# A change to a kernel

A Trainium2 kernel in Tile. Each change is traced through the code before it is run; then its result is given, and at the end why.

## The inputs

From the reference program:

~~~python
D_MODEL = 2048
BATCH = 1
SEQ = 512
DEPTH = 1
D_MIX = D_MODEL
POOL_WIDTH = D_MIX // 2
SSM_WIDTH = D_MIX - POOL_WIDTH
POOL_WINDOWS = (2, 4, 8, 16)
N_POOL_GROUPS = len(POOL_WINDOWS)
POOL_GROUP = POOL_WIDTH // N_POOL_GROUPS
SSM_GROUP = 16
N_SSM_GROUPS = SSM_WIDTH // SSM_GROUP
SSM_STATE = 64
PLE_DIM = 256
EPS = 1e-6
DT_MIN = 1e-3
DT_MAX = 1e-1
A_RE_MAX = -1e-4
HEAD_DIM = 128
N_HEADS_TOTAL = D_MODEL // HEAD_DIM
N_HEADS_A = N_HEADS_TOTAL // 2
N_HEADS_B = N_HEADS_TOTAL - N_HEADS_A
DIFF_QK_DIM = HEAD_DIM // 2
WIDTH_A = N_HEADS_A * HEAD_DIM
WIDTH_B = N_HEADS_B * HEAD_DIM
MIX_WIDTH = WIDTH_A + WIDTH_B
IN_PROJ_WIDTH = 3 * WIDTH_A + 3 * WIDTH_B
DILATED_PATTERNS = ((128, 1), (512, 4), (2048, 16))
D_FF = -(-8 * D_MODEL // (3 * 256)) * 256
ROPE_THETA = 10000.0
RMS_EPS = 1e-6
Q_BLOCK = 128
_drawn_inputs = setup_inputs
def setup_inputs(seed=0):
    out = dict(first_inputs(seed))
    for name, value in second_inputs(seed + 1).items():
        if name != "x":
            out[name + "_2"] = value
    return out
def setup_inputs(seed=0):
    import zlib
    import numpy as np
    out = dict(_drawn_inputs(seed))
    spreads = {}
    factors = {'norm_gain': 5.49,
     'pool_scale': 8.0,
     'a_re': 64.0,
     'a_im': 41.984,
     'log_dt': 42.064,
     'b_re': 59.024,
     'b_im': 59.128,
     'c_re': 59.432,
     'c_im': 58.4,
     'final_gain': 2.741,
     'g_pre_attn_2': 3.83,
     'g_out_a_2': 22.126,
     'lambda_k1_2': 4.821,
     'lambda_q2_2': 64.0,
     'lambda_k2_2': 64.0,
     'g_subln_b_2': 24.564,
     'g_post_attn_2': 10.019,
     'g_pre_ffn_2': 2.985,
     'g_post_ffn_2': 11.849,
     'w_ple_gate': 2.99}
    for name, (base, spread) in spreads.items():
        noise = np.random.default_rng([zlib.crc32(name.encode()), seed]).standard_normal(out[name].shape)
        drawn = base * np.exp(spread * noise) if base else spread * noise
        out[name] = __import__('jax').numpy.asarray(drawn.astype(out[name].dtype))
    for name, factor in factors.items():
        out[name] = (out[name] * factor).astype(out[name].dtype)
    return out
~~~

## The kernel

This version passes the check below. Parts that the changes do not touch are left out, as marked.

~~~python
import math
from contextlib import ExitStack
import numpy as np
import concourse.bass as bass
import concourse.tile as tile
from concourse import mybir
from concourse.masks import make_identity
F32 = mybir.dt.float32
F32R = mybir.dt.float32r
I32 = mybir.dt.int32
AF = mybir.ActivationFunctionType
ALU = mybir.AluOpType
MUL, ADD, SUB, MAX = ALU.mult, ALU.add, ALU.subtract, ALU.max
P = 128
S = 512
D = 2048
KT = D // P
# ... lines 18 to 28 left out
class Kernel:
# ... lines 30 to 33 left out
        self.wp = pool("wp", bufs=1)
        self.t4p = pool("t4p", bufs=30)
        self.t2p = pool("t2p", bufs=8)
# ... lines 37 to 40 left out
        self.auxp = pool("auxp", bufs=3, space=bass.MemoryType.PSUM)
# ... lines 42 to 46 left out
    def make_plan(self):
# ... lines 48 to 50 left out
        add = lambda segs, k0=0, nk=KT: groups.append((segs, range(k0, k0 + nk, self.KP)))
        self.paired = []
        for c0 in (2048, 0, 1024, 3072):
            for g in range(2):
                add([(win, c0 + g * S, S)])
        wg = m("w_glu")
        for q in range(4):
            add([(wg, q * 256, 256), (wg, 1024 + q * 256, 256)], 0, 8)
        wp = self.a["w_pool"].rearrange("o g c d -> (o g) c d")
        for q in range(2):
            add([(wp[2 * q], 0, 256), (wp[2 * q + 1], 0, 256)], 0, 2)
        for g in range(4):
            add([(m("w_out"), g * S, S)])
        for g in range(4):
            add([(m("w_ple"), g * S, S)], 0, 2)
            add([(m("w_ple_gate"), g * S, S)])
        for g in (2, 3):
            add([(m("w_ple_gate"), g * S, S)])
        for n, (kind, b) in enumerate(self.BATCHES):
            if n == 3:
                add([(w2, 2048 + b * S, S)])
                for c in (b * S, b * S + 256):
                    add([(w2, c, 256), (w2, 1024 + c, 256)])
                continue
            for c in (0, 1024, 0, 1024, 2048)[2 * (n > 0):]:
                c += 3072 if kind == "b" else 0
                half = [(w2, c + b * 256, 256), (w2, c + 512 + b * 256, 256)]
                if c in (3072, 4096):
                    self.paired.append(half)
                add(half if c in (3072, 4096) else [(w2, c + b * S, S)])
        order = [b * 4 + h + (8 if kind == "b" else 0) for kind, b in self.BATCHES for h in range(0, 4, 2)]
        for g in (0, 1, 2, 3, 2, 3):
            for k in order:
                add([(m("w_out_2"), g * S, S)], k, 2)
        g2, u2, d2 = m("w_gate_2"), m("w_up_2"), m("w_down_2")
        for n in (0, 1, 0, 1, *range(2, self.NS)):
            add([(g2, n * 256, 256), (u2, n * 256, 256)])
        for n in range(self.NS, self.NU):
            groups.append((((g2, n * 256), (u2, n * 256)), range(-8, 0)))
        for q in range(4):
            groups.append(([(d2, q * S, S)], self.down_order(q)))
        self.pieces = [(segs, k) for segs, ks in groups for k in ks]
        self.at = self.loaded = self.halved = 0
        self.raw, self.wts = {}, {}
# ... lines 95 to 97 left out
    KP = 2
    BATCHES = (("b", 0), ("b", 1), ("a", 0), ("a", 1))
    def side(self, steps, ticks, least=1):
        steps = list(steps)
        self.sides.append([steps, max(len(steps) / ticks, least), 0])
        return self.sides[-1]
# ... lines 104 to 112 left out
    def finish(self, s):
        for f in s[0]:
            if f is not None:
                f()
        s[0] = []
    @staticmethod
    def steps(g, n):
        def rest():
            for _ in g:
                pass
        return [lambda: next(g, None)] * (n - 1) + [rest]
    def name(self, s):
        self.n += 1
        return f"{s}_{self.n}"
    def pair(self, s):
        return self.t4p.tile([P, 2, S], F32R, tag="t4", name=self.name(s))
    def t4(self, s, shape, dt=F32):
        return self.t4p.tile(shape, dt, tag="t4", name=self.name(s))
    def t2(self, s, shape=(P, S)):
        return self.t2p.tile(list(shape), F32, tag="t2", name=self.name(s))
# ... lines 133 to 139 left out
        return self.auxp.tile([P, S], F32, tag="aux", name=self.name(s))
    def row(self, s):
        return self.rowp.tile([P, S], F32, tag="row", name=self.name(s))
    def dram(self, s, shape):
        return self.dp.tile(list(shape), F32, tag=s, name=s)
# ... lines 145 to 151 left out
    def stt(self, o, x, s, y, op0, op1):
        self.nc.vector.scalar_tensor_tensor(o, x, s, y, op0=op0, op1=op1)
# ... lines 154 to 158 left out
    def prefetch(self, nload, nsplit):
        while self.loaded < min(nload, len(self.pieces)):
            self.load()
# ... lines 162 to 164 left out
    def load(self):
        nc, KP = self.nc, self.KP
        segs, k0 = self.pieces[self.loaded]
        raw = self.wp.tile([P, KP, S], F32, tag="raw", bufs=4, name=self.name("raw"))
        o = 0
        if k0 < 0:
            v = raw.rearrange("p w (b c) -> p w b c", b=4)
            for i, (w, c0) in enumerate(segs):
                rows = lambda k: slice(k * P, k * P + P)
                nc.sync.dma_start(v[:, i, 0:2], w[rows(k0 + 8), c0:c0 + 256].rearrange("p (b c) -> p b c", b=2))
                nc.sync.dma_start(v[:, i, 3], w[rows(k0 + 16), c0:c0 + P])
                nc.sync.dma_start(v[:, i, 2], w[rows(k0 + 16), c0 + P:c0 + 256])
        else:
            for w, c0, n in segs:
                for k in self.parts(self.loaded):
                    nc.sync.dma_start(raw[:, k, o:o + n], w[(k0 + k.start) * P:(k0 + k.stop) * P, c0:c0 + n]
                                      .rearrange("(a p) n -> p a n", p=P))
                o += n
        self.raw[self.loaded] = raw
        self.loaded += 1
    def halve_steps(self):
        nc, KP, n = self.nc, self.KP, self.halved
        raw, k0 = self.raw.pop(n), self.pieces[n][1]
        self.halved += 1
        if n < len(self.pieces) - 1:
            hi = self.wp.tile([P, KP, S], F32R, tag="whi", bufs=3, name=self.name("whi"))
# ... lines 191 to 195 left out
        def plain():
            for k in self.parts(n):
                h, l, r = hi[:, k], lo[:, k], raw[:, k]
                if n < 2 * KT // KP:
# ... lines 200 to 230 left out
    def piece(self):
        self.prefetch(self.at + 6, self.at + 3)
        self.at += 1
        return self.wts.pop(self.at - 1)
    def gemm(self, x, tok=False, ps=None, half=None, hook=None):
        nc = self.nc
        nk = len(x)
        ps = ps or [self.mm() for _ in range(2 if tok and half is not None else 4)]
        cs = slice(0, S) if half is None else slice(half * 256, half * 256 + 256)
        def dot(i, k, a, hi, lo):
            c = slice(i * P, i * P + P)
            for j, (wt, xi) in enumerate(((hi, 0), (hi, 1), (lo, 0))):
# ... lines 243 to 262 left out
    def rsqrt(self, v, n):
# ... lines 264 to 266 left out
        for _ in range(3):
# ... lines 268 to 275 left out
    def rsq(self, ss, n, scale=1.0 / D):
# ... lines 277 to 284 left out
    def trig(self, sn, cs, ang, shape, tag):
# ... lines 286 to 289 left out
        self.stt(r, t, -C1, ang, MUL, ADD)
        self.stt(r, t, -C2, r, MUL, ADD)
        self.stt(r, t, -C3, r, MUL, ADD)
        self.ts(r, r, PI_LO, ALU.min, -PI_LO, MAX)
        self.act(sn, r, AF.Sin)
        self.stt(t, r, -1.0, r, MUL, MAX)
        self.act(cs, t, AF.Sin, scale=-1.0, bias=self.halfpi[:shape[0]])
    def exp(self, o, x, shape, tag):
        n, r, p = (self.t2(f"{tag}{q}", shape) for q in "nrp")
        b = self.t2p.tile(list(shape), I32, tag="t2", name=self.name(tag))
# ... lines 300 to 302 left out
        self.stt(r, n, -0.693359375, x, MUL, ADD)
        self.stt(r, n, 0.693359375 - math.log(2), r, MUL, ADD)
        self.ts(r, r, -0.5, MAX, 0.5, ALU.min)
        self.ts(p, r, 1.0 / 5040, MUL)
        for f in (720, 120, 24, 6, 2, 1):
            self.stt(p, p, 1.0 / f, r, ADD, MUL)
# ... lines 309 to 311 left out
    def setup(self):
# ... lines 313 to 319 left out
        vecs = self.const("vecs", [P, sum(n for _, n in VECS)])
# ... lines 321 to 326 left out
    def load_x(self):
        self.xt = []
        for k in range(0, KT, 2):
            t = self.t4("x", [P, 2, S])
# ... lines 331 to 335 left out
        self.X = [None] * KT
    def scale_x(self, k):
        raw, g = self.xt[k], self.cols["norm_gain"][:, k:k + 1]
        pr = self.X[k] = self.pair("X")
        self.act(pr[:, 0, :], raw, AF.Identity, scale=g)
        self.stt(pr[:, 1, :], raw, g, pr[:, 0, :].bitcast(F32), MUL, SUB)
# ... lines 342 to 352 left out
    def ssm_scalars(self):
        nc, a, c = self.nc, self.a, self.const
        G = 64
        w = self.t4("ssw", [P, 14, G])
        are, aim, dt, lam, mag, ang, sn, cs, den, nre, t = (w[:, i, :] for i in range(11))
# ... lines 358 to 392 left out
        tmp = self.t4("sstmp", [P, 2, 4, G])
# ... lines 394 to 413 left out
    def ssm_tables(self):
        nc, a, q = self.nc, self.a, self.q
        G, N, CH = 64, 64, 16
        b1, b2 = self.t4("b1", [P, G, CH]), self.t4("b2", [P, G, CH])
# ... lines 418 to 428 left out
        self.bb1, self.bb2 = self.t4("bb1", [P, G, CH]), self.t4("bb2", [P, G, CH])
        t = self.t4("bbt", [P, G, CH])
# ... lines 431 to 440 left out
        self.dsk = self.t4("dsk", [P, 8, 2, 16])
# ... lines 442 to 446 left out
    def c_table(self, which):
        d = self.t4("d", [P, 64, 16])
# ... lines 449 to 453 left out
    def powers(self, dst, i0, gs, m1, m2):
        ng = gs.stop - gs.start
        shp = [P, ng, 8, 16]
        tmp = self.t4("pwt", shp)
# ... lines 458 to 462 left out
    def ssm_in_steps(self, h):
# ... lines 464 to 467 left out
        st = [dict() for _ in range(4)]
        gs = [slice(h * 32 + j * 8, h * 32 + j * 8 + 8) for j in range(4)]
        def pw(j):
            st[j]["pw"] = self.t4("pw", [P, 8, 8, 16])
            self.powers(st[j]["pw"], 1, gs[j], self.bb1, self.bb2)
        def wb(j, g4):
            if g4 == 0:
                st[j]["wb"] = self.t4("wb", [P, 8, P])
# ... lines 476 to 480 left out
        def uu(j):
            if h == 0:
                self.U[j] = self.t4("U", [P, 2, 8, 64])
# ... lines 484 to 494 left out
        steps = [lambda: pw(0)]
        for j in range(4):
            steps += [lambda j=j: (uu(j), wb(j, 0)), lambda j=j: wb(j, 1)]
            if j < 3:
                steps.append(lambda j=j: pw(j + 1))
            steps.append(lambda j=j: xx(j))
        return steps
# ... lines 502 to 512 left out
    def ssm_out_steps(self):
        nc = self.nc
        self.g = [None] * 8
        st = {}
        def init():
            self.d2 = self.c_table(1)
            self.kd = self.dram("kd", [8, P, 2, 256])
            z = self.t4("z", [P, 8, P])
            nc.gpsimd.memset(z, 0.0)
            for h in range(2):
                nc.gpsimd.dma_start(self.kd[:, :, h, P:].rearrange("n p e -> p n e"), z)
            m, d = self.t2("dm", [P, 16]), self.dsk.rearrange("p n h c -> p (n h) c")
            self.tt(m, self.quads[:, :16], self.quads[:, 16:], ADD)
            self.tt(d, d, m[:, None, :].to_broadcast([P, 16, 16]), MUL)
        def tab(n):
            o = st["o", n] = self.t4("O", [P, 2, 4, 8, 16])
            for h in range(2):
                self.powers(o[:, h], 0, slice(h * 32 + n * 4, h * 32 + n * 4 + 4), self.d1, self.d2)
        def kk(n):
            ps = self.aux("kk")
            bb = self.bb1.rearrange("p g c -> p (g c)")
            for h in range(2):
                for lag0 in range(2):
                    for q in range(4):
                        g = h * 32 + n * 4 + q
                        x = self.d1[:, g, :] if lag0 else st["o", n][:, h, q, 1:8].rearrange("p i c -> p (i c)")
                        c = slice(h * P + 112, h * P + P) if lag0 else slice(h * P, h * P + 112)
                        w = min(g, 62) * 16
                        nc.tensor.matmul(ps[q * 32:q * 32 + 32, c], bb[:, w:w + 32], x, start=True, stop=True)
            e = self.t2("e", [P, 2, P])
            nc.scalar.copy(e, ps[:, :256].rearrange("p (h e) -> p h e", h=2))
            self.tt(e[:, :, 112:], e[:, :, 112:], self.dsk[:, n], ADD)
            nc.gpsimd.dma_start(self.kd[n, :, :, :P], e)
            T = st["T", n] = self.t4("T", [P, 8, P])
            kd = self.kd[n]
            for i in range(8):
                h, q = divmod(i, 4)
                row = q * 32 + (16 if h * 32 + n * 4 + q == 63 else 0)
                (nc.sync if h else nc.gpsimd).dma_start(
                    T[:, i, :], bass.AP(tensor=kd.tensor, offset=kd.offset + h * 256 + row * 512,
                                        ap=[[16, 8], [512, 16], [1, P]]))
        def sx(j):
            st["yv", j] = self.t4("yv", [P, 8, P])
            for h in range(2):
                sx = st["sx", j, h] = self.t2("sx", [P, 8, 64])
                nc.vector.memset(sx[:, :, 0], 0.0)
                for r in range(2):
                    nc.scalar.copy(sx[r * 64:r * 64 + 64, :, 1:64],
                                   self.XS[h * 64:h * 64 + 64, 0:63, r, j * 8:j * 8 + 8].rearrange("p k g -> p g k"))
        def mm(j, g4):
            T, o = st.pop(("T", 2 * j + g4)), st.pop(("o", 2 * j + g4))
            ps = self.aux("mm")
            for gg in range(4):
                g = g4 * 4 + gg
                out = [ps[h * 64:h * 64 + 64, gg * P:(gg + 1) * P] for h in range(2)]
                for h in range(2):
                    nc.tensor.matmul(out[h], self.U[j][:, h, g, :], T[:, h * 4 + gg, :], start=True, stop=False)
                for h in range(2):
                    nc.tensor.matmul(out[h], st["sx", j, h][:, g, :], o[:, h, gg].rearrange("p i c -> p (i c)"),
                                     start=False, stop=True)
            nc.scalar.copy(st["yv", j][:, :, g4 * 64:(g4 + 1) * 64].rearrange("p i (g c) -> p g i c", g=4),
                           ps.rearrange("p (g i c) -> p g i c", g=4, i=8))
        def fin(j, s2):
            if s2 == 0:
                st["gt", j] = self.t4("g", [P, 2, S])
            gt = [st["gt", j][:, h] for h in range(2)]
            ps = self.aux("fin")
            for b in range(4):
                nc.tensor.transpose(ps[:, b * P:(b + 1) * P], st["yv", j][:, 7 - (4 * s2 + b), :], self.ident)
            for h in range(2):
                self.act(chunked(gt[h])[:, 4 * s2:4 * s2 + 4, :],
                         ps.rearrange("p (b h k) -> p b h k", h=2, k=64)[:, :, h, :], AF.Gelu_apprx_tanh)
# ... lines 585 to 595 stand in the diff
            if n % 2 and n > 2:
                steps += [lambda j=n // 2: fin(j - 1, 0), lambda j=n // 2: fin(j - 1, 1)]
        return steps + [lambda: fin(3, 0), lambda: fin(3, 1)], [lambda f=f: halve(f) for f in range(8)]
    def gates(self, n, dst):
        nc = self.nc
        for g in range(2):
            ps = self.gemm(self.X)
            for i in range(4):
                t = self.t2("gt")
                if n == 0:
                    self.tt(natural(t), chunked(ps[i]), chunked(self.r1row), MUL)
                else:
                    self.tt(t, ps[i], self.r1row, MUL)
                    self.act(t, t, AF.Silu)
                f = g * S + i * P
                nc.scalar.dma_start(dst[f:f + P, :], t)
    def pool_steps(self):
        nc = self.nc
        rc = self.const("rc", [P, 16])
        self.PX = [None] * 8
        st = {}
        def init():
            it = self.const("rci", [P, 16], I32)
            nc.gpsimd.iota(it, pattern=[[1, 16]], base=1, channel_multiplier=0)
            nc.vector.tensor_copy(rc, it)
            nc.vector.reciprocal(rc, rc)
        def load(f):
            st[f] = self.t2("pu")
            nc.sync.dma_start(st[f], self.pin[f * P:(f + 1) * P, :])
        def mean(f):
            w = 2 << (f // 2)
            u = v = st.pop(f)
            two = self.t4("pv", [P, 2, S])
            for i in range(f // 2 + 1):
                n, o = 1 << i, two[:, i % 2]
                nc.vector.tensor_copy(o[:, :n], v[:, :n])
                self.tt(o[:, n:], v[:, n:], v[:, :S - n], ADD)
                v = o
            self.tt(v[:, :w], v[:, :w], rc[:, :w], MUL)
            self.tt(v[:, :w], v[:, :w], u[:, :w], SUB)
            self.stt(v[:, w:], v[:, w:], 1.0 / w, u[:, w:], MUL, SUB)
            pr = self.PX[f] = self.pair("pl")
            nc.scalar.copy(chunked(pr[:, 0, :]), natural(v))
            self.tt(chunked(pr[:, 1, :]), natural(v), chunked(pr[:, 0, :].bitcast(F32)), SUB)
        steps = [init, lambda: load(0)]
        for f in range(8):
            if f < 7:
                steps.append(lambda f=f: load(f + 1))
            steps.append(lambda f=f: mean(f))
        return steps
    def w_pool(self):
        nc = self.nc
        for gp in range(2):
            hi, lo = self.piece()
            for i in range(4):
                g = 2 * gp + i // 2
                ps = self.mm()
                f = gp * 4 + i
                gt = self.t2("pg")
                nc.sync.dma_start(gt, self.pgate[f * P:(f + 1) * P, :])
                for k in range(2):
                    for j, (wt, xi) in enumerate(((hi, 0), (hi, 1), (lo, 0))):
                        nc.tensor.matmul(ps, wt[:, k, i * P:(i + 1) * P], self.PX[2 * g + k][:, xi, :],
                                         start=(k == 0 and j == 0), stop=(k == 1 and j == 2))
                self.stt(gt, ps, self.cols["pool_scale"][:, f:f + 1], gt, MUL, MUL)
# ... lines 661 to 663 left out
    def glu(self):
        nc = self.nc
        self.Y = [None] * 16
        for q in range(4):
            gts = [self.t2("sg") for _ in range(2)]
# ... lines 669 to 679 left out
    def w_out(self, ada):
        nc = self.nc
        self.H, self.PX = [], []
        def px(k):
            t = self.t2("p")
            nc.sync.dma_start(t, self.a["pT"][k * P:(k + 1) * P, :])
            self.PX.append(self.pair("px"))
            self.split(self.PX[k], t)
        for g in range(4):
            xs = []
            def load(f):
                xs.append(self.t2("hx"))
                nc.sync.dma_start(xs[-1], self.a["xT"][f * P:(f + 1) * P, :])
            load(4 * g)
            load(4 * g + 1)
            if g == 3:
                self.finish(ada)
                self.side([lambda k=k: px(k) for k in range(2)], 8, 0)
            ps = self.gemm(self.Y)
            for i in range(4):
                if i < 2:
                    load(4 * g + i + 2)
# ... lines 702 to 705 left out
                self.H.append(pr)
    def ple(self):
# ... lines 708 to 714 left out
        def evict(g, ps, pp, cs):
            sgs = [self.t2("sg") for _ in range(4)]
            for i in range(4):
                self.act(sgs[i][:, cs], ps[i][:, cs], AF.Sigmoid)
            for i in range(4):
# ... lines 720 to 727 left out
                else:
                    self.tt(acc[0][:, cs], acc[0][:, cs], sq[:, cs], ADD)
                    self.stt(acc[1][:, cs], sq[:, cs], fg2[:, f:f + 1], acc[1][:, cs], MUL, ADD)
        def norm(hf):
            cs = slice(hf * 256, hf * 256 + 256)
# ... lines 733 to 737 left out
            self.ts(v, ps[:, :4], 1.0 / D, MUL)
# ... lines 739 to 750 left out
        for g in range(4):
            ps = self.gemm(px)
            pp = self.t4("pp", [P, 2, S]), self.t4("pp", [P, 2, S])
            pp = [pp[i // 2][:, i % 2, :] for i in range(4)]
            for i in range(4):
                nc.scalar.copy(pp[i], ps[i])
                if i % 2 == 0:
                    h2 = self.t4("h2", [P, 2, S])
                self.h2.append(h2[:, i % 2, :])
                H = self.H[4 * g + i].bitcast(F32)
                self.tt(self.h2[-1], H[:, 0, :], H[:, 1, :], ADD)
            pps.append(pp)
# ... lines 763 to 767 left out
        s = self.side(self.norm_steps(norm(0), 0), 32)
        for g in (2, 3):
            evict(g, self.gemm(self.H, half=1), pps[g], slice(256, S))
        self.finish(s)
    def norm_steps(self, g, hf, lead=4):
        n = lambda: next(g, None)
        st = [None] * lead + [n, None, n, None, None, None, lambda: (n(), n())]
        return st + [lambda k=k: self.mod_step(k, hf) for k in range(KT)]
# ... lines 776 to 782 left out
    def colsum(self, ps, acc, cs=slice(0, S)):
        for n, c in enumerate(range(cs.start, cs.stop, P)):
            self.nc.tensor.matmul(ps[:, n:n + 1], acc[:, c:c + P], self.ones, start=True, stop=True)
    def ada_setup(self):
        self.sc = self.const("siluc", [P, 16])
        self.tc.keep_in_program_order(self.nc.scalar.activation(self.sc, self.cols["c_2"], AF.Silu))
# ... lines 789 to 793 left out
    def ada_steps(self):
        nc = self.nc
        w = self.a["w_ada_2"].rearrange("o k n -> (o k) n")
        st = {}
        def load(i):
            if i < 192 and i not in st:
                c, kp = divmod(i, 8)
                st[i] = self.t4("wa", [P, 2, S])
                ld = nc.sync.dma_start(st[i], w[kp * 256:(kp + 1) * 256, c * S:(c + 1) * S].rearrange("(a p) n -> p a n", p=P))
                if c >= 20:
                    self.tc.keep_in_program_order(ld)
        def step(c, kp):
            load(c * 8 + kp)
            if c * 8 + kp + 1 != 160:
                load(c * 8 + kp + 1)
            if kp == 0:
                st["acc", c] = self.t2("ada")
            acc, t = st["acc", c], st.pop(c * 8 + kp)
            for i in range(2):
# ... lines 813 to 815 left out
                else:
                    self.stt(acc, t[:, i, :], self.sc[:, k:k + 1], acc, MUL, ADD)
        def turn(c):
            t = self.t2("adt")
            nc.vector.transpose(t, st.pop(("acc", c)))
            st["sum", c] = self.small("ada", 16, 2)
            nc.vector.tensor_reduce(st["sum", c], t.rearrange("p (b i) -> p b i", i=32), axis=mybir.AxisListType.X, op=ADD)
        def fin(c):
            ps = self.aux("fin")
            nc.tensor.matmul(ps[:32, :16], self.quads, st.pop(("sum", c)), start=True, stop=True)
# ... lines 826 to 829 left out
        def part(c0, c1):
            steps = []
            for c in range(c0, c1):
                for kp in range(8):
                    steps.append(lambda c=c, kp=kp: step(c, kp))
                    if kp == 1 and c > c0:
                        steps.append(lambda c=c: turn(c - 1))
                    if kp == 5 and c > c0:
                        steps.append(lambda c=c: fin(c - 1))
            return steps + [lambda: turn(c1 - 1)] + [None] * 3 + [lambda: fin(c1 - 1)]
# ... lines 840 to 846 left out
    def mod_step(self, k, hf, src=None):
        dst, x, rrow, co, sh = self.modding
        cs = slice(hf * 256, hf * 256 + 256)
# ... lines 850 to 856 left out
        self.stt(t, x[k][:, cs], co[:, k:k + 1], rrow[:, cs], MUL, MUL)
        self.act(pr[:, 0, cs], t, AF.Identity, bias=sh[:, k:k + 1])
        self.stt(pr[:, 1, cs], t, sh[:, k:k + 1], pr[:, 0, cs].bitcast(F32), ADD, SUB)
    def attn_tables(self):
        nc, a = self.nc, self.a
        big = self.bigp.tile([P, 8, S], F32, tag="big", name="tab")
        cosA, sinA, cosB, sinB, mult, mskA, mskB, posf = (big[:, i, :] for i in range(8))
        self.tab = (cosA, sinA, cosB, sinB, mult, mskA, mskB)
        fr = self.const("freq", [P, 2])
        nc.gpsimd.dma_start(fr, a["freq"])
        pos = self.t2p.tile([P, S], I32, tag="t2", name="pos")
        nc.gpsimd.dma_start(pos, a["positions_2"].to_broadcast([P, S]))
        nc.vector.tensor_copy(posf, pos)
        for i, (cs, sn) in enumerate(((cosA, sinA), (cosB, sinB))):
# ... lines 871 to 877 left out
        yi = self.t2p.tile([P, S], I32, tag="t2", name="yi")
# ... lines 879 to 896 left out
    def lambdas(self):
        nc, a = self.nc, self.a
        v = self.t2("lam", [P, 4, 64])
        for i, n in enumerate(("lambda_q1_2", "lambda_k1_2", "lambda_q2_2", "lambda_k2_2")):
# ... lines 901 to 910 left out
    def project(self, x, cs, sn, h):
        ps = self.gemm(x)
        o = self.qk()
# ... lines 914 to 916 left out
    def qk(self):
        o = [self.t4("qk", [P, 2, S]) for _ in range(2)]
# ... lines 919 to 928 left out
    def values(self, x):
        ps = self.gemm(x, tok=True)
        v = [self.t4("v", [P, 2, S]) for _ in range(2)]
# ... lines 932 to 934 left out
    def logits(self, qs, ks, i):
        n = (i + 1) * P
        ps = [self.aux("logits") for _ in qs]
# ... lines 938 to 955 left out
    def head_steps(self, kind, qs, ks, v, h, gain, f):
        nc = self.nc
        mult, mskA, mskB = self.tab[4:]
        st = {}
        def scores(i):
# ... lines 961 to 963 left out
            if kind == "a":
# ... lines 965 to 967 left out
            else:
# ... lines 969 to 974 left out
                self.ts(d1, d1, self.lam, MUL, -1.0, MUL)
                self.stt(p, p1, d1, p, MUL, ADD)
            st["p", i] = p
        def turn(i):
            p = st.pop(("p", i))
            pt = self.aux("turn")
            for b in range(i + 1):
                nc.tensor.transpose(pt[:, b * P:(b + 1) * P], p[:, b * P:(b + 1) * P], self.ident)
            st["pT", i] = self.t2("pT", [P, (i + 1) * P])
            nc.scalar.copy(st["pT", i], pt[:, :(i + 1) * P])
        def mix(i):
            pT = st.pop(("pT", i))
            po = self.aux("mix")
            for b in range(i + 1):
                nc.tensor.matmul(po[:, :P], pT[:, b * P:(b + 1) * P], v(b, h), start=(b == 0), stop=(b == i))
            nc.vector.tensor_copy(st["os"][:, i * P:(i + 1) * P], po[:, :P])
            junk = self.t2("oq", [P, P])
            self.act(junk, po[:, :P], AF.Square, accum_out=st["ss"][:, i:i + 1])
            if i < 3:
                return
            den, ss, os = st["den"], st["ss"], st["os"]
            nc.vector.reciprocal(den, den)
            self.tt(ss, ss, den, MUL)
            self.tt(ss, ss, den, MUL)
            r = self.rsq(ss, 4, scale=1.0 / P)
            fc = self.small("f", 4)
            self.tt(fc, r, den, MUL)
            for i in range(4):
                self.ts(os[:, i * P:(i + 1) * P], os[:, i * P:(i + 1) * P], fc[:, i:i + 1], MUL)
        def last():
            os, pm = st["os"], self.aux("last")
            for i in range(4):
                nc.tensor.transpose(pm[:, i * P:(i + 1) * P], os[:, i * P:(i + 1) * P], self.ident)
            mx = self.t2("mx")
            self.ts(mx, pm, gain, MUL)
            if self.keep:
                self.M[f] = self.pair("M")
                self.split(self.M[f], mx)
            else:
                nc.sync.dma_start(self.mixd[f * P:(f + 1) * P, :], mx)
        b = lambda g, i: lambda: g(i)
        return [(b(scores, i), b(turn, i), b(mix, i)) for i in range(4)], last
    def attn_steps(self, kind, b, heads, q, k, v):
        units = []
        for h in heads:
            if kind == "b":
                two = lambda t: [t[h][:64], t[h][64:]]
                u, last = self.head_steps("b", two(q), two(k), v, h, self.gsub, 8 + b * 4 + h)
            else:
                u, last = self.head_steps("a", [q[h]], [k[h]], v, h, self.cols["g_out_a_2"], b * 4 + h)
            units += [(*x, last if i == 3 else None) for i, x in enumerate(u)]
        steps = []
        for n in range(len(units) + 6):
            for back, which in ((0, 0), (1, 1), (2, 2), (6, 3)):
                if 0 <= n - back < len(units) and units[n - back][which]:
                    steps.append(units[n - back][which])
        return steps[:-1] + [None] * 6 + steps[-1:]
    def attention(self):
        nc = self.nc
        cosA, sinA, cosB, sinB = self.tab[:4]
        self.mixd, self.x1d = self.dram("mixd", [D, S]), self.dram("x1d", [S, D])
        self.order = [b * 4 + h + (8 if kind == "b" else 0) for kind, b in self.BATCHES for h in range(4)]
# ... lines 1037 to 1050 stand in the diff
            self.M[f] = self.pair("M")
            self.split(self.M[f], t)
        s = self.side(self.norm_steps(self.norm1(1), 1), 32)
        q, k = self.qk(), self.qk()
        for hf in range(2):
            cs = slice(hf * 256, hf * 256 + 256)
            for o in (q, k):
                ps = self.gemm(x, half=hf)
                for i in range(4):
# ... lines 1060 to 1066 stand in the diff
            t = (cosB, sinB, 32) if kind == "b" else (cosA, sinA, 64)
            if n == 3:
                break
            if n == 0:
                self.side(self.rope(q, *t) + self.rope(k, *t), 10)
            else:
                q, r = self.project(x, *t)
                self.side(r, 10)
                k, r = self.project(x, *t)
                self.side(r, 10)
            v = self.values(x)
            if s:
                self.finish(s)
            s = self.side(self.attn_steps(kind, b, range(4), q, k, v), (47, 47, 31)[n])
        v = self.values(x)
        qk, r = self.project(x, *t)
        self.finish(s)
        self.keep = True
        self.side([None] * 2 + [lambda f=f: load(f) for f in self.order[:12]], 14)
# ... lines 1086 to 1092 stand in the diff
        M = Lazy(self.M, self.order)
        co = self.const("cogt", [P, 16])
        self.tt(co, self.mod[:, 32:48], self.cols["g_post_attn_2"], MUL)
        corow = [self.row("rrow")] + [self.wide(s) for s in ("rxrow", "acc1", "acc2")]
        self.side([None] * 2 + [lambda g=g: self.rows(corow[g], co[:, 4 * g:4 * g + 4], 4) for g in range(4)], 12)
        x = [[self.t4("mo", [P, 2, S]) for _ in range(2)] for _ in range(4)]
        mo = lambda b, g: x[b][g // 2][:, g % 2, :]
        ss = self.ss = self.const("ssf", [P, 2, 4, 4])
        self.x2d = self.dram("x2d", [S, D])
        def evict(g, ps, b0):
            for i, p in enumerate(ps):
                self.act(self.t2("sq"), p, AF.Square, accum_out=ss[:, 0, b0 + i, g:g + 1])
                self.tt(mo(b0 + i, g), p, corow[g], MUL)
        def root(n, b0, st):
# ... lines 1107 to 1118 stand in the diff
            st["n", g] = [self.t2("xn") for _ in range(2)]
            for i in range(2):
                self.ts(st["n", g][i], mo(b0 + i, g), st[1][:, i:i + 1], MUL)
        def turn(g, st):
            n = st.pop(("n", g))
            st["t"] = [self.aux("turn") for _ in range(2)]
            for i in range(4):
                for b in range(2):
                    nc.tensor.transpose(st["t"][i // 2][:, (i % 2 * 2 + b) * P:(i % 2 * 2 + b + 1) * P],
                                        n[b][:, i * P:i * P + P], self.ident)
        def mod(k, hf, st):
            i = k % 4
            self.mod_step(k, hf, st["t"][i // 2][:, i % 2 * 256:i % 2 * 256 + 256])
            st["done"] = k
# ... lines 1133 to 1142 stand in the diff
            s = self.side(steps, len(steps))
            def until(k):
                while st["done"] < k:
                    f = s[0].pop(0)
                    if f:
                        f()
            return until
# ... lines 1150 to 1155 stand in the diff
        def halves():
            for hf in range(2):
                hook = chain(hf)
                for n in range(2):
                    if hf == 0:
                        evict(n + 2, self.gemm(M, tok=True, half=1), 2)
                    else:
                        self.up(n, self.gemm(F, half=0, hook=hook0 if n == 0 else None), slice(0, 256))
                hook0 = hook
            self.low.close()
            self.F, self.M = F, None
            if self.NS < self.NU:
                self.sp = self.ctx.enter_context(tc.tile_pool(name="sp", bufs=1, reuse_waits="tile"))
                self.C = [None] * 8
                self.side([None] * 10 + [x for k in range(4) for x in (lambda k=k: self.sums(k), *[None] * 4)], 32)
            for n in range(2):
                self.up(n, self.gemm(F, half=1, hook=hook if n == 0 else None), slice(256, S))
        halves()
        for n in range(2, self.NS):
            hook = None
            if n == self.NS - 1 < self.NU - 1:
                hook = lambda k: self.sums(k // 2 + 1) if k in (6, 8, 10, 12) else None
            self.up(n, self.gemm(F, hook=hook))
    def up(self, n, ps, cs=slice(0, S)):
        for i in range(2):
            t = self.t2("u")
            self.act(t[:, cs], ps[i][:, cs], AF.Silu)
            self.tt(t[:, cs], t[:, cs], ps[2 + i][:, cs], MUL)
            self.nc.gpsimd.dma_start(self.us[n][i * P:(i + 1) * P, cs], t[:, cs])
    def sums(self, k):
        nc = self.nc
        A, B = self.F[k], self.F[k + 8]
        x, y = self.t2("sa"), self.t2("sb")
        for t, pr in ((x, A), (y, B)):
            v = pr.bitcast(F32)
            self.tt(t, v[:, 0, :], v[:, 1, :], ADD)
        s, r = self.t2("s12", (P, 2, 256)), self.t2("s34", (P, 2, 256))
        self.tt(s[:, 0], y[:, 256:], x[:, 256:], SUB)
        self.tt(s[:, 1], s[:, 0], x[:, :256], ADD)
        self.tt(r[:, 0], x[:, :256], x[:, 256:], SUB)
        self.tt(r[:, 1], s[:, 1], y[:, :256], SUB)
        s12 = self.t4("s12", [P, 2, 2, 256], F32R)
        if k % 2 == 0:
            self.s3 = self.t4("s3", [P, 2, 2, 256], F32R)
            if k < 4:
                self.s4 = self.t4("s4", [P, 2, 2, 256], F32R)
        s3 = self.s3[:, k % 2]
        s4 = self.s4[:, k % 2] if k < 4 else A[:, :, 256:]
        for pr, src in ((s12, s), (s3, r[:, 0]), (s4, r[:, 1])):
            nc.scalar.copy(pr[:, 0], src)
            self.tt(pr[:, 1], src, pr[:, 0].bitcast(F32), SUB)
        op = lambda t: (t[:, 0], t[:, 1])
        self.C[k] = (op(A[:, :, :256]), op(s12[:, :, 1]), op(B[:, :, :256]), op(s3), op(s12[:, :, 0]), op(s4),
                     op(B[:, :, 256:]))
    RIGHT = ((0, 0), (1, 1), (0, 3), (0, 1), (1, 0), (0, 2), (1, 2))
    def seven(self, n, todo, after):
        nc = self.nc
        ps = [(self.mm if j < 5 else lambda: self.aux("p7"))().rearrange("p (w t) -> p w t", w=2) for j in range(7)]
        c, v, w = (self.t2(x, (P, 2, 256)) for x in ("c1", "cv", "cw"))
        out = [self.t2(f"c{x}", (P, 2, 256)) for x in (11, 22, 12, 21)]
        ev = {
# ... lines 1217 to 1231 left out
        for k in range(8):
            W = self.take()
            steps = self.ahead() + [lambda: None] * 4
            plan = {0: steps[0], 1: steps[1], 3: steps[2], 5: steps[3]}
            for j, (part, slot) in enumerate(self.RIGHT):
                hi, lo = W[2 * part:2 * part + 2]
                for s in range(2):
                    for i, (wt, xi) in enumerate(((hi, 0), (hi, 1), (lo, 0))):
# ... lines 1240 to 1247 left out
                if todo and (k > 0 or j > 0):
                    todo.pop(0)()
# ... lines 1250 to 1253 left out
    def take(self):
# ... lines 1255 to 1257 left out
        return self.wts.pop(self.at - 1)
# ... lines 1259 to 1261 left out
    def ffn(self):
# ... lines 1263 to 1269 left out
        def fetch(nload, nsplit):
            while ready[0] < min(nload, len(order)):
                i = ready[0]
                if i < NU or i % NU >= R:
                    u = order[i][1]
                    raws[i] = [self.t2("ur") for _ in range(2)]
                    for j in range(2):
                        self.tc.keep_in_program_order(
                            nc.sync.dma_start(raws[i][j], self.us[u][j * P:(j + 1) * P, :]))
                ready[0] += 1
            while ready[1] < min(nsplit, len(order)):
                i = ready[1]
                if i in raws:
                    us[i] = [self.pair("u") for _ in range(2)]
                    for pr, src in zip(us[i], raws.pop(i)):
# ... lines 1285 to 1299 left out
        def gain():
            co = self.const("cogf", [P, 16])
            self.tt(co, self.mod[:, 80:96], self.cols["g_post_ffn_2"], MUL)
            self.G = [self.t4("G", [P, 2, S]) for _ in range(2)]
# ... lines 1304 to 1312 left out
        def x2_load(b):
            x2[b] = [self.t4("x2", [P, 2, S]) for _ in range(2)]
            for h in range(2):
                self.tc.keep_in_program_order(
                    nc.sync.dma_start(x2[b][h].rearrange("p a n -> p (a n)"),
                                      self.x2d[b * P:(b + 1) * P, h * 1024:h * 1024 + 1024]))
        ada = self.side([None] * 4 + self.ada(20, 24), 80)
        i = 0
        for q in range(4):
            if q % 2 == 0:
                for b in range(4):
                    f[b * 2 + q // 2] = self.t4("f", [P, 2, S])
            ps = [self.mm() for _ in range(4)]
            tail = 4 if q == 3 else 0
            if q == 3:
                self.side([lambda b=b: x2_load(b) for b in range(4)], 20, 0)
            for n in range(NU - tail):
                fetch(i + 4, i + 2)
                hi, lo = self.piece()
                u, k0 = us.pop(i) if i % NU < NU - R or q == 3 else us[i], order[i][1]
                for a in range(2):
                    for b in range(4):
                        for j, (xi, wt) in enumerate(((0, hi), (1, hi), (0, lo))):
# ... lines 1336 to 1343 left out
            self.side([None] * 2 + [lambda b=b, q=q: square(b, q) for b in range(4)], 12)
            if q == 1:
                self.finish(ada)
                self.side(self.steps(gain(), 5) + [lambda b=b, q=q: scale(b, q) for q in range(2) for b in range(4)], 30)
            if q == 2:
                self.side([None] * 4 + [lambda b=b: scale(b, 2) for b in range(4)], 20)
        fetch(i + 4, i + 4)
        w = [self.piece() for _ in range(4)]
        u = [us.pop(i + n) for n in range(4)]
        for b in range(4):
            for n in range(4):
                for a in range(2):
                    for j, (xi, h) in enumerate(((0, 0), (1, 0), (0, 1))):
# ... lines 1357 to 1364 left out
            for h in range(2):
                self.stt(x2[b][h], f[2 * b + h], r, x2[b][h], MUL, ADD)
# ... lines 1367 to 1376 left out
def layouts(a):
    r = {n: a[n] for n in INS}
    r["xT"] = a["x"][0].reshape(64, 8, D).transpose(2, 1, 0).reshape(D, S)
    r["pT"] = a["p"][0, 0].T
    r["vecs"] = np.concatenate([a[n].reshape(-1, P) for n, _ in VECS]).T
# ... lines 1382 to 1398 left out
        self.tiles, self.order = tiles, order
# ... lines 1400 to 1403 left out
def blocks(K, a, dbg):
# ... lines 1405 to 1412 left out
    K.ud = [K.dram(f"ud{f}", [8, 16 * 512]) for f in range(8)]
# ... lines 1414 to 1417 left out
    s = K.side([None] * 5 + K.steps(K.ssm_scalars(), 7), 16)
    ps = K.gemm(K.X, hook=lambda k: K.scale_x(k + 4) if k + 4 < KT else None)
    first = [K.t2("u") for _ in range(4)]
    for i in range(4):
        K.nc.scalar.copy(first[i], ps[i])
    K.finish(s)
    out, halve = K.ssm_out_steps()
    n1 = lambda: next(norm, None)
    K.side([None, n1, None, n1] + [None] * 6 + [n1] + [lambda i=i: put(i, first[i], first[i]) for i in range(4)], 15)
    ssm = K.side([None] + K.steps(K.ssm_tables(), 5) + [None] * 4 + K.ssm_in_steps(0) + K.ssm_in_steps(1)
# ... lines 1428 to 1431 left out
    K.pin, K.pgate, K.sgate = (K.dram(n, [1024, S]) for n in ("pin", "pgate", "sgate"))
# ... lines 1433 to 1435 left out
    ada = K.side(ada[:24] + [None] * 28 + ada[24:], 96, 0)
# ... lines 1437 to 1439 left out
    K.finish(ssm)
    K.finish(ada)
    for f in halve:
        f()
    K.side(K.pool_steps(), 30)
    K.glu()
    K.w_pool()
    K.side([None] * 24 + [x for f in K.steps(K.attn_tables(), 7) for x in (f, None, None, None, None)], 90)
    ada = K.side(K.ada(5, 9), 48, 0)
    K.w_out(ada)
    ada = K.side(K.ada(9, 12), 60, 0)
    K.ple()
    K.finish(ada)
# ... lines 1453 to 1455 left out
def kernel(**inputs):
# ... lines 1457 to 1460 left out
    for n, v in layouts({n: np.asarray(v) for n, v in inputs.items()}).items():
        arrays[f"in_{n}_dram"] = v
        aps[n] = nc.dram_tensor(f"in_{n}_dram", v.shape, mybir.dt.from_np(v.dtype), kind="ExternalInput").ap()
    out = nc.dram_tensor("out_0_dram", (1, S, D), F32, kind="ExternalOutput").ap()
# ... lines 1465 to 1467 left out
~~~

## The check

Each version is built for the chip and then run in the instruction-level simulator with its race detector on. The run must end, and the outputs must be finite and agree with the reference within bounds. A version can fail by a data race, a semaphore race, a deadlock, NaN or inf, wrong values, a read of memory that it has not written, or a refusal by the build. The simulator fills memory that was never written with NaN and refuses most reads of bytes that still belong to an earlier tile. Tile gives a tile its slot at its first write; tiles of one tag take their slots in the order in which the code first writes them, while other ready work may be reordered; a deadlock over slots is found when the kernel is built.

## Change 1, to the kernel above

~~~diff
--- before.py
+++ after.py
@@ -585,11 +585,11 @@
         def halve(f):
             self.g[f] = self.pair("g")
             self.split(self.g[f], st["gt", f % 4][:, f // 4])
-        steps = [init, None, lambda: tab(0), None, lambda: tab(1), None, lambda: tab(2), None, lambda: kk(0), None,
+        steps = [init, None, lambda: tab(0), None, lambda: tab(1), None, lambda: tab(2), lambda: kk(0), None, lambda: kk(1), None,
                  lambda: sx(0)]
         for n in range(8):
-            if n < 7:
-                steps.append(lambda n=n: (n < 5 and tab(n + 3), kk(n + 1)))
+            if n < 6:
+                steps.append(lambda n=n: (n < 5 and tab(n + 3), kk(n + 2)))
             steps.append(lambda n=n: mm(n // 2, n % 2))
             if n % 2 and n < 7:
                 steps.append(lambda n=n: sx(n // 2 + 1))
@@ -1037,14 +1037,20 @@
         self.M = [None] * KT
         self.keep = False
         x, fg = self.H, self.cols["final_gain"]
+        turned = []
         def x1(f):
             t = self.t2("x1")
             self.stt(t, self.h2[f], fg[:, f:f + 1], self.rxrow, MUL, MUL)
-            u = self.t2("x1t")
-            nc.vector.transpose(u, t)
-            for b in range(4):
-                nc.gpsimd.dma_start(self.x1d[:, f * P + b * 32:f * P + b * 32 + 32].rearrange("(c p) i -> p c i", p=32),
-                                  u[b * 32:b * 32 + 32, :].rearrange("p (c i) -> p c i", i=32))
+            if f % 4 == 0:
+                turned[:] = [self.t2("x1t", [P, 4, 4, 32]) for _ in range(4)]
+            for c in range(4):
+                nc.vector.transpose(turned[c][:, :, f % 4, :], t[:, c * P:c * P + P].rearrange("p (c i) -> p c i", i=32))
+            if f % 4 == 3:
+                for c in range(4):
+                    for b in range(4):
+                        nc.gpsimd.dma_start(self.x1d[c * P:c * P + P, f // 4 * S + b * P:f // 4 * S + b * P + P]
+                                            .rearrange("(c p) i -> p c i", p=32),
+                                            turned[c][b * 32:b * 32 + 32].rearrange("p c f i -> p c (f i)"))
         def load(f):
             t = self.t2("ml")
             nc.sync.dma_start(t, self.mixd[f * P:(f + 1) * P, :])
@@ -1060,7 +1066,7 @@
                     nc.scalar.copy(o[i][:, cs], ps[i][:, cs])
             if hf == 0:
                 self.finish(s)
-        self.side([None] * 14 + [lambda f=f: x1(f) for f in range(KT)], 60, 0)
+        self.side([None] * 6 + [lambda f=f: x1(f) for f in range(KT)], 52, 0)
         self.adas = self.side(self.ada(12, 20), 165, 0)
         s = None
         for n, (kind, b) in enumerate(self.BATCHES):
@@ -1086,7 +1092,7 @@
         s = self.side(r + self.attn_steps(kind, b, (0, 1), qk[:2], qk[2:], v), 16)
         qk, r = self.project(x, *t)
         self.finish(s)
-        self.side(r + self.attn_steps(kind, b, (2, 3), [0, 0] + qk[:2], [0, 0] + qk[2:], v), 11)
+        self.side(r + [None] * 6 + self.attn_steps(kind, b, (2, 3), [0, 0] + qk[:2], [0, 0] + qk[2:], v), 13)
         self.modding = self.H = None
     def w_out2(self):
         nc, tc = self.nc, self.tc
@@ -1107,12 +1113,18 @@
             v = self.small("w2s", 2, 2)
             nc.vector.tensor_reduce(v, ss[:, n, b0:b0 + 2], axis=mybir.AxisListType.X, op=ADD)
             st[n] = self.rsq(v, 2)
-        def load(b, g, st):
-            st[b, g] = self.t2("xr")
-            nc.gpsimd.dma_start(st[b, g], self.x1d[b * P:(b + 1) * P, g * S:(g + 1) * S])
+        x1s = {}
+        def load(b0):
+            x1 = x1s[b0] = [[self.t4("xr", [P, 2, S]) for _ in range(2)] for _ in range(2)]
+            for g in range(2):
+                for b in range(2):
+                    nc.gpsimd.dma_start(x1[b][g].rearrange("p g n -> p (g n)"),
+                                        self.x1d[(b0 + b) * P:(b0 + b + 1) * P, g * 1024:g * 1024 + 1024])
         def add(b, g, st):
-            o = mo(b, g)
-            self.stt(o, o, st[0][:, b % 2:b % 2 + 1], st.pop((b, g)), MUL, ADD)
+            o, x1 = mo(b, g), x1s[b & 2][b % 2][g // 2][:, g % 2].rearrange("p (b f i) -> p f b i", f=4, i=32)
+            for f in range(4):
+                v = o[:, f * P:f * P + P].rearrange("p (b i) -> p b i", i=32)
+                self.stt(v, v, st[0][:, b % 2:b % 2 + 1], x1[:, f], MUL, ADD)
             self.act(self.t2("sq"), o, AF.Square, accum_out=ss[:, 1, b, g:g + 1])
             nc.gpsimd.dma_start(self.x2d[b * P:(b + 1) * P, g * S:(g + 1) * S], o)
         def normed(g, b0, st):
@@ -1133,10 +1145,8 @@
         def chain(hf):
             b0, st = 2 * hf, {"done": -1}
             units = [(b0 + i, g) for g in range(4) for i in range(2)]
-            steps = [lambda: [load(*u, st) for u in units[:3]], None, lambda: root(0, b0, st), None]
-            for n, u in enumerate(units):
-                steps.append(lambda n=n, u=u: (add(*u, st), n < 5 and load(*units[n + 3], st)))
-            steps += [None, lambda: root(1, b0, st), None, lambda: normed(0, b0, st), None]
+            steps = [None, None, lambda: root(0, b0, st), None] + [lambda u=u: add(*u, st) for u in units]
+            steps += [lambda: hf == 0 and load(2), lambda: root(1, b0, st), None, lambda: normed(0, b0, st), None, None, None]
             for g in range(4):
                 steps += [lambda g=g: (turn(g, st), g < 3 and normed(g + 1, b0, st)), None]
                 steps += [lambda k=k: mod(k, hf, st) for k in range(4 * g, 4 * g + 4)]
@@ -1150,6 +1160,7 @@
         for g in range(4):
             evict(g, self.gemm(M, tok=True, half=None if g < 2 else 0), 0)
         self.finish(self.adas)
+        load(0)
         F = self.M
         self.mod_begin(F, None, None, ("g_pre_ffn_2",), 3)
         self.us = [self.dram(f"us{n}", [256, S]) for n in range(self.NU)]
~~~

### Trace

1. The hunks, in order.
   - `ssm_out_steps`: `kk(1)` moves before `sx(0)`, and the loop now runs `kk(n + 2)` for n < 6. It touches `"T"` tiles (tag t4), `e` (t2), aux PSUM and DRAM `kd`.
   - `x1`: four `turned` tiles (t2) each collect four features, and the stores to `x1d` use a new column order.
   - x1 side: 6 idle steps over 52 ticks, instead of 14 over 60.
   - Last attention side: six extra `None` steps, 13 ticks.
   - `load(b0)` in `w_out2`: four `xr` tiles (t4) replace the t2 loads, and `add` reads them permuted.
   - `chain`: loads are removed, and `load(2)` comes after the adds when hf is 0.
   - `load(0)` follows `self.finish(self.adas)`.

2. Does each `kk` find its table? The prologue makes tab 0, 1, 2 and then kk 0, 1. At n=0 tab(3) comes before kk(2). At n=4, tab(7) and kk(6). At n=5, `n < 5` is false and kk(7) reads `st["o", 7]` from n=4. At n=6 and 7 nothing is added. mm(0) pops T0 and O0, and mm(7) pops T7, which kk(7) wrote. The pops in `mm` never precede the read by `kk` of the same index. The indices are complete.

3. Can the earlier `kk` read stale `kd`? `init` stores zeros to columns 128 and up, and `kk(n)` stores `[:P]` of `kd[n]` before loading T from that same n. The gpsimd and sync queues both read it. The Trainium skill says queue order does not order DMAs, so a completion wait is required. The accesses remain ordinary DRAM-tile accesses whose dependencies are tracked. Each n has its own row, so moving kk(1) reuses no row.

4. Does the extra T fit? At n=3 the old order holds T3 and T4 after its `kk`. The new one holds T3, T4 and T5. That is one more 4 KiB slot of the 30 under t4, and the pool's size is unchanged. O3 to O6, U, the tables and the remaining X pairs share the tag. The tick counts and the release points of X sit partly in left-out lines (1428 to 1439), so no total can be formed. This is a risk of a build-time slot cycle, without a proof.

5. Is the transpose layout right? For c=1, f=5 (f % 4 = 1), the input is `t[:, 128:256]` as [128, 4, 32] and the output is `turned[1][:, :, 1, :]`, also [128, 4, 32] with a block step of 128 floats. The Trainium skill describes the Vector transpose as independent 32x32 blocks. Partition b*32+r, block c', element i therefore gets token 128 + c'*32 + r, feature 5*128 + b*32 + i. Input and output start at partition 0 in SBUF and have equal dtype.

6. Do the stores cover it? At f=7 each c,b store reads `[32, 4, 128]` and writes rows c*128 onward and columns 512 + b*128 onward, viewed as [32, 4, 128]. Inside a group the stored column is b*128 + f*32 + i. Over 4 c and 4 b this fills [512, 512], and the groups at f=3, 7, 11 and 15 fill all 2048 columns. Every f%4 plane is written before the store. The SBUF side takes its partitions from dim 0 only.

7. Does `add` undo the order? `x1s[b & 2][b % 2][g // 2][:, g % 2]` for b=3, g=3 gives `x1s[2][1][1][:, 1]`, that is rows 384 to 511 and columns 1536 to 2047. The view `(b f i) -> f b i` sliced at f is [128, 4, 32]. The output `o[:, f*P:...]` viewed `(b i)` matches it element by element. Four slices of 128 cover 512. The in-place output has the same pattern as its first input. Values agree.

8. Is `xr` written before its read? `load(0)` runs before `halves()`, and `chain(0)` adds b=0 and 1. `load(2)` comes after those eight adds, and `chain(1)` is traced afterwards. With hf=1 the expression is False and nothing loads. The `x1d` reads need the x1 stores of every group, which were traced in attention before w_out2. 52 ticks from n=0 end well inside the (47, 47, 31) batches.

9. Slots at `load(0)`: M holds 16 pairs, `mo` at most 8 tiles and xr 4, giving at most 28 of 30. At `load(2)` the first four xr have had their last reader, so it is again at most 28, provided F reuses M's tiles; `mod_step`'s lines 850 to 856 are left out. The old t2 `xr` pressure disappears.

10. Does the longer last side finish late? 13 ticks start with the first gemm over `M`. Head 3's `last` makes the final M pair, index 15 in the order, by tick 13. `Lazy` and the exact tick placement are left out. Counting one tick per k, as the 32-tick sides over two gemms suggest, 13 precedes 15. Head 2's `last` comes several units earlier.

11. t2 occupancy with `turned`: the pool has 8 slots. x1(0) first writes four tiles and keeps them until f=3. Beside them, `t` lives for one step, `acc` of ada for a chunk (two overlap until `turn`), and `pT` from turn to mix. That is 4+1+2+1 = 8 at worst. During `adt`, `t` is absent, so it is 4+2+1+1 = 8. `scores` may add p and p1, but their tags are in left-out lines 938 to 974. Were they t2, p(n-1), p(n), p1 and pT with acc and `turned` would make 9 and could form a cycle. The printed lines do not place them there, so this stays open.

12. Weighing: the layout, indices, DRAM order and write-before-read all close. The remaining hazard is a slot deadlock found at build, from the four long-held `turned` tiles or the third T. The riskiest new access is the permuted read in `add`, closed by `rearrange("p (b f i) -> p f b i", f=4, i=32)` against the store's `(f i)` order. The forecast is a pass, with deadlock as the main alternative.

Verdict before the run: it passes the check (chance of passing: 62 in 100).

### Result

The version deadlocked.

~~~text
DeadlockException: Deadlock detected!
Tile oq_1612_9934 (needed by I-9935, InstActivation from kernel.py::155) is waiting for a slot of tag 't2' of pool 't2p' (bufs=8); all of that tag's slots are held by ada_1562_9740, os_1575_9782, pT_1607_9908, p_1600_9875, x1t_1557_9718, x1t_1558_9719, x1t_1559_9720, x1t_1560_9721.
Tile turn_1622_9995 (needed by I-9996, InstMatmult from kernel.py::982) is waiting for a slot of tag 'aux' of pool 'auxp' (bufs=3); all of that tag's slots are held by logits_1614_9937, logits_1615_9938, mix_1611_9931.
Tile whi_1646_10079 (needed by I-10081, InstTensorCopy from kernel.py::206) is waiting for a slot of tag 'whi' of pool 'wp' (bufs=3); all of that tag's slots are held by whi_1594_9844, whi_1609_9913, whi_1625_10004.
Tile raw_1660_10146 (needed by I-10147, InstDMACopy from kernel.py::180) is waiting for a slot of tag 'raw' of pool 'wp' (bufs=4); all of that tag's slots are held by raw_1593_9841, raw_1608_9910, raw_1624_10001, raw_1645_10076.
If the tiles on a line above must be live at the same time, raise bufs= for their tag or give some of them another tag.
  line 1476, in kernel: with tile.TileContext(nc) as tc, ExitStack() as ctx:
~~~

## Trying a fix

`oq_1612` of `mix` waits for `t2`, whose 8 slots hold `ada_1562`, `os_1575`, `pT_1607`, `p_1600` and `x1t_1557` to `x1t_1560`. Step 11 suspected this tag but left out `os` and `oq`. `x1(0)` first writes all four `turned` tiles; only the stores at `f % 4 == 3` finish with them. The `x1` temporary of a later feature comes behind `oq` in tag order, so those stores cannot be reached. `turned[:] = [...]` set it off; the `whi` and `raw` lines follow. A repair must hold no `t2` tile across steps, yet keep the 512-byte runs and the column order. One step can take four features of one token block, needing only `t` and `u`. Moving `turned` to `t4` would load a tag already crowded by `H`, `h2`, `qk` and `v`.

~~~diff
--- before.py
+++ after.py
@@ -1038,18 +1038,18 @@
         self.keep = False
         x, fg = self.H, self.cols["final_gain"]
-        turned = []
-        def x1(f):
+        def x1(n):
+            g, c = divmod(n, 4)
+            cs = slice(c * P, c * P + P)
             t = self.t2("x1")
-            self.stt(t, self.h2[f], fg[:, f:f + 1], self.rxrow, MUL, MUL)
-            if f % 4 == 0:
-                turned[:] = [self.t2("x1t", [P, 4, 4, 32]) for _ in range(4)]
-            for c in range(4):
-                nc.vector.transpose(turned[c][:, :, f % 4, :], t[:, c * P:c * P + P].rearrange("p (c i) -> p c i", i=32))
-            if f % 4 == 3:
-                for c in range(4):
-                    for b in range(4):
-                        nc.gpsimd.dma_start(self.x1d[c * P:c * P + P, f // 4 * S + b * P:f // 4 * S + b * P + P]
-                                            .rearrange("(c p) i -> p c i", p=32),
-                                            turned[c][b * 32:b * 32 + 32].rearrange("p c f i -> p c (f i)"))
+            v = t.rearrange("p (c f i) -> p f c i", f=4, i=32)
+            for j in range(4):
+                f = 4 * g + j
+                self.stt(v[:, j], self.h2[f][:, cs].rearrange("p (c i) -> p c i", i=32), fg[:, f:f + 1],
+                         self.rxrow[:, cs].rearrange("p (c i) -> p c i", i=32), MUL, MUL)
+            u = self.t2("x1t")
+            nc.vector.transpose(u, t)
+            for b in range(4):
+                nc.gpsimd.dma_start(self.x1d[cs, g * S + b * P:g * S + b * P + P].rearrange("(c p) i -> p c i", p=32),
+                                    u[b * 32:b * 32 + 32, :].rearrange("p (c n) -> p c n", c=4))
         def load(f):
             t = self.t2("ml")
~~~

With `x1t` gone from the long-held tiles, the message's list leaves four `t2` slots free. Each `x1` step needs two and ends their use itself. The transposed blocks keep the order `(b f i)` that `add` reads. The new risk is in `t4`: a group's two `h2` tiles are released only at its fourth step, though likely still before the old 14-in-60 spacing would release them. The deadlocked run left the 13-tick last side and the `xr` tiles untested. Chance of passing: 73 in 100.

The patched version passed the check.

The pass confirms that no `t2` tile of `x1` needs to outlive its step. It does not show that a repair must hold none across steps, as the try put it. The patched version was not run on a chip. The patch cures the fault for the check. It gives up the one wide `stt` per feature for four narrow ones, and a group's `h2` tiles now go together. The `xr` tiles and the longer last side passed together with it, so this pass proves neither alone. That `t4` is too crowded for `turned` rests partly on left-out lines.

## Why change 1 failed

The check states the deciding rule: a tag's tiles are first written in code order. A tile without a slot therefore blocks each later tile of its tag, including one whose step would free a slot. Before the change each `x1` step took one `x1t`, transposed into it and issued its stores at once, so no group waited for a later step.

On a chip. The build stops while the instructions are being ordered, so no program exists and nothing reaches a chip.

The trace in hindsight. Step 11 went wrong. It found the four long-held tiles but closed at "4+1+2+1 = 8 at worst". It did not count `os`, which `st["os"]` keeps through a whole head, or the scratch `junk = self.t2("oq", [P, P])`. Its hypothetical ninth tile rested on `p1` and two `p` tiles in left-out lines, while `oq` stands in a printed one.

The printed order in `attn_steps`, `((0, 0), (1, 1), (2, 2), (6, 3))`, shows that when `mix` writes `oq`, the newer `pT` and the newest `p` are both still unread. With four slots gone, `ada`, `os`, `p` and `pT` take the other four, and none is left for `oq`. Step 11 also stopped at slot counts and did not ask whether the `x1` steps that end a group queue behind the tile that waits.

Step 12 then preferred a pass over a count left open. Step 4's suspicion about the third T is not what the message reports, and the patched version keeps that schedule and passes.

To carry over. When a change holds several tiles of a shared tag across interleaved steps, list every other live tile of that tag at each step, short-lived scratch such as `oq` and whole-head tiles such as `os` included. Then check whether the steps that free the group queue behind the tile that finds no slot.
